# A change to a kernel

A Trainium2 kernel in Tile for eight cores. Each change is traced through the code before it is run; then its result is given, and at the end why.

## The inputs

From the reference program:

~~~python
D_MODEL = 1024
BATCH = 1
SEQ = 512
DEPTH = 1
N_BRANCH = 4
BRANCH_WIDTH = D_MODEL // 4
HEAD_DIM = 64
N_HEADS_SB = BRANCH_WIDTH // HEAD_DIM
N_HEADS_FOX = BRANCH_WIDTH // HEAD_DIM
D_CONV_A = BRANCH_WIDTH
D_SB = N_HEADS_SB * HEAD_DIM
D_FOX = N_HEADS_FOX * HEAD_DIM
D_CONF = BRANCH_WIDTH
CONV_A_WIDTH = 3
CONF_WIDTH = 31
Q_BLOCK = 128
D_IN_PROJ = 3 * D_CONV_A + 3 * D_SB + 3 * D_FOX + N_HEADS_FOX + 2 * D_CONF
N_GROUPS = 4
EXPERTS_PER_GROUP = 8
N_EXPERTS = N_GROUPS * EXPERTS_PER_GROUP
TOP_K_IN_GROUP = 2
D_EXPERT = D_MODEL // 4
EPS = 1e-6
kernel_name = "hybrid_gated_mixers_hmoe"
_drawn_inputs = setup_float32
def setup_float32(seed: int = 0) -> dict:
    key = jax.random.key(0)
    ks = jax.random.split(key, 24)
    f32 = jnp.float32
    def nrm(k, shape, fan_in):
        return jax.random.normal(k, shape, f32) * (fan_in ** -0.5)
    def gain(k, shape):
        return 1.0 + 0.02 * jax.random.normal(k, shape, f32)
    def small(k, shape):
        return 0.02 * jax.random.normal(k, shape, f32)
    return {
        "x": jax.random.normal(ks[0], (BATCH, SEQ, D_MODEL), f32),
        "mix_norm_g": gain(ks[1], (DEPTH, D_MODEL)),
        "w_in": nrm(ks[2], (DEPTH, D_MODEL, D_IN_PROJ), D_MODEL),
        "b_forget": jax.random.uniform(ks[3], (DEPTH, N_HEADS_FOX), f32, 1.0, 5.0),
        "conv_a_w": nrm(ks[4], (DEPTH, CONV_A_WIDTH, D_CONV_A), CONV_A_WIDTH),
        "conf_dw_w": nrm(ks[5], (DEPTH, CONF_WIDTH, D_CONF), CONF_WIDTH),
        "conf_dw_b": small(ks[6], (DEPTH, D_CONF)),
        "conf_ln_g": gain(ks[7], (DEPTH, D_CONF)),
        "conf_ln_b": small(ks[8], (DEPTH, D_CONF)),
        "w_branch": nrm(ks[9], (DEPTH, N_BRANCH, BRANCH_WIDTH, D_MODEL), BRANCH_WIDTH),
        "w_gate": nrm(ks[10], (DEPTH, N_BRANCH, D_MODEL, D_MODEL), D_MODEL),
        "b_gate": small(ks[11], (DEPTH, N_BRANCH, D_MODEL)),
        "w_out": nrm(ks[12], (DEPTH, D_MODEL, D_MODEL), D_MODEL),
        "ffn_norm_g": gain(ks[13], (DEPTH, D_MODEL)),
        "w_router_group": nrm(ks[14], (DEPTH, D_MODEL, N_GROUPS), D_MODEL),
        "w_router_expert": nrm(ks[15], (DEPTH, D_MODEL, N_GROUPS, EXPERTS_PER_GROUP), D_MODEL),
        "w_expert_gate": nrm(ks[16], (DEPTH, N_EXPERTS, D_MODEL, D_EXPERT), D_MODEL),
        "w_expert_up": nrm(ks[17], (DEPTH, N_EXPERTS, D_MODEL, D_EXPERT), D_MODEL),
        "w_expert_down": nrm(ks[18], (DEPTH, N_EXPERTS, D_EXPERT, D_MODEL), D_EXPERT),
        "final_norm_g": gain(ks[19], (D_MODEL,)),
    }
def setup_float32(seed=0):
    import zlib
    import numpy as np
    out = dict(_drawn_inputs(seed))
    spreads = {}
    factors = {'conf_dw_b': 2.875,
     'conf_ln_g': 4.015,
     'conf_ln_b': 11.432,
     'b_gate': 5.959,
     'final_norm_g': 7.978,
     'ffn_norm_g': 3.2}
    for name, (base, spread) in spreads.items():
        noise = np.random.default_rng([zlib.crc32(name.encode()), seed]).standard_normal(out[name].shape)
        drawn = base * np.exp(spread * noise) if base else spread * noise
        out[name] = __import__('jax').numpy.asarray(drawn.astype(out[name].dtype))
    for name, factor in factors.items():
        out[name] = (out[name] * factor).astype(out[name].dtype)
    return out
def setup_inputs():
    return {k: jnp.asarray(v).astype(jnp.bfloat16) for k, v in setup_float32(0).items()}
~~~

## The kernel

This version passes the check below.

~~~python
import numpy as np
import ml_dtypes
import concourse.bass as bass
import concourse.tile as tile
from concourse import mybir
from concourse.kernels.custom_comms.mesh import tile_mesh_allgather_device, tile_mesh_alltoall_device
BF = mybir.dt.bfloat16
F32 = mybir.dt.float32
FH = mybir.dt.float16
I32 = mybir.dt.int32
U16 = mybir.dt.uint16
A = mybir.ActivationFunctionType
OP = mybir.AluOpType
AX = mybir.AxisListType
RG = [list(range(8))]
EPS = 1e-6
NEG = -1.0e30
def input_shard_spec():
    ax = ("core_a", "core_b", "hbm")
    return {
        "w_gate": (None, None, None, ax),
        "b_gate": (None, None, ax),
        "w_branch": (None, None, None, ax),
        "conv_a_w": (None, None, ax),
        "conf_dw_w": (None, None, ax),
        "conf_dw_b": (None, ax),
        "conf_ln_g": (None, ax),
        "conf_ln_b": (None, ax),
        "w_expert_gate": (None, ax, None, None),
        "w_expert_up": (None, ax, None, None),
        "w_expert_down": (None, ax, None, None),
    }
def _tables():
    i = np.arange(128)
    bf = ml_dtypes.bfloat16
    ident = np.eye(128, dtype=np.float32)
    cb = np.concatenate([
        (i[:, None] < i[None, :]).astype(np.float32),
        np.where(i[None, :] > i[:, None], NEG, 0.0),
        (i[:, None] % 32 == np.arange(32)[None, :]).astype(np.float32),
        (i[:, None] < np.arange(64)[None, :]).astype(np.float32),
        np.ones((128, 128), np.float32),
    ], axis=1).astype(bf)
    cf = np.concatenate([
        ident,
        (i[:, None] % 64 == i[None, :] % 64).astype(np.float32),
        i[:, None].astype(np.float32),
        (i[:, None] % 32 == i[None, :] % 32).astype(np.float32),
    ], axis=1).astype(np.float32)
    pcb = np.zeros((8, 128, 576), np.float32)
    pcf = np.zeros((8, 128, 4), np.float32)
    for c in range(8):
        sb = 1.0 if c < 4 else 0.0
        fx = 1.0 - sb
        pcb[c, :, 0:128] = -sb * (i[:, None] >= i[None, :])
        pcb[c, :, 128:256] = -sb
        pcb[c, :, 256:384] = np.where(i[:, None] >= i[None, :], NEG, 0.0) if c < 4 else np.where(i[:, None] > i[None, :], NEG, 0.0)
        pcb[c, :, 384:448] = fx
        pcb[c, :, 448 + 64:576] = sb
        pcf[c, :, 0] = sb
        pcf[c, :, 1] = fx
        pcf[c, :, 2] = -fx
    return ident.astype(bf), cb, cf, pcb.astype(bf), pcf
def kernel(tc, ins, outs):
    nc = tc.nc
    out = outs[0]
    ident_np, cb_np, cf_np, pcb_np, pcf_np = _tables()
    t_ident = nc.inline_tensor(ident_np, name="tab_ident")
    t_cb = nc.inline_tensor(cb_np, name="tab_cb")
    t_cf = nc.inline_tensor(cf_np, name="tab_cf")
    t_pcb = nc.inline_tensor(pcb_np, name="tab_pcb")
    t_pcf = nc.inline_tensor(pcf_np, name="tab_pcf")
    xall_d = nc.dram_tensor("xall_d", [512, 1024], BF)
    eng = mybir.EngineType
    with tc.manual_schedule(engines={eng.PE, eng.Activation, eng.DVE, eng.SP}), tc.tile_pool(name="sb", bufs=1) as sb, tc.tile_pool(name="rot", bufs=6) as rot, tc.psum_pool(name="ps", bufs=1) as ps, \
            tc.psum_pool(name="psr", bufs=4) as psr:
        def mm_tile(dt=F32, shape=(128, 512)):
            return psr.tile(list(shape), dt, tag="mm", name="mm")
        def z_tile(b, dt=F32):
            return ps.tile([128, 512], dt, name=f"z{b}", tag=f"z{b}")
        ALIAS = {"yex": "wgt", "x2Tf": "sp0", "xg0": "xsa", "psend0": "xT", "psend1": "wcat", "recv0": "yall", "recv1": "prt", "oall0": "wo"}
        def S(shape, dt, name):
            return sb.tile(shape, dt, name=name, tag=ALIAS.get(name, name))
        def T(shape, dt, name):
            return rot.tile(shape, dt, name=name, tag="tmp")
        mult, add, sub = OP.mult, OP.add, OP.subtract
        V, G, C, PE = nc.vector, nc.gpsimd, nc.scalar, nc.tensor
        warm = S([128, 512], BF, "warm")
        V.memset(warm[:], 0.0)
        wcat = S([128, 8, 384], BF, "wcat")
        V.memset(wcat[:, :, 129:160], 0.0)
        xsa = S([128, 4, 1024], BF, "xsa")
        for t in range(0, 4, 2):
            nc.sync.dma_start(out=xsa[:, t:t + 2, :], in_=ins["x"][0, t * 128:(t + 2) * 128, :].rearrange("(t p) d -> p t d", p=128))
        xs = [xsa[:, t, :] for t in range(4)]
        ident = S([128, 128], BF, "ident")
        C.dma_start(out=ident[:], in_=t_ident[:])
        gm = S([128, 8], BF, "gm")
        C.dma_start(out=gm[:], in_=ins["mix_norm_g"][0].rearrange("(k p) -> p k", p=128))
        C.preload_act_table_set("natural_log_exp_and_others")
        pid = nc.sync.partition_id()
        w2 = ins["w_in"][0]
        hd = pid % 4
        base = (pid // 4) * 768 + hd * 64 + 768
        def wload(dst, src):
            nc.sync.dma_start(out=dst, in_=src)
        wload(wcat[:, :, 256:288], w2[:, bass.ds(pid * 32 + 2308, 32)].rearrange("(k p) c -> p k c", p=128))
        wload(wcat[:, :, 288:320], w2[:, bass.ds(pid * 32 + 2564, 32)].rearrange("(k p) c -> p k c", p=128))
        wload(wcat[:, :, 320:352], w2[:, bass.ds(pid * 32, 32)].rearrange("(k p) c -> p k c", p=128))
        wload(wcat[:, :, 352:384], w2[:, bass.ds(pid * 32 + 512, 32)].rearrange("(k p) c -> p k c", p=128))
        wload(wcat[:, :, 128:129], w2[:, bass.ds(hd + 2304, 1)].rearrange("(k p) c -> p k c", p=128))
        wload(wcat[:, :, 160:192], w2[:, bass.ds(pid * 32 + 256, 32)].rearrange("(k p) c -> p k c", p=128))
        wload(wcat[:, :, 192:256], w2[:, bass.ds(base + 512, 64)].rearrange("(k p) c -> p k c", p=128))
        wload(wcat[:, :, 0:64], w2[:, bass.ds(base, 64)].rearrange("(k p) c -> p k c", p=128))
        wload(wcat[:, :, 64:128], w2[:, bass.ds(base + 256, 64)].rearrange("(k p) c -> p k c", p=128))
        ph = S([128, 4], F32, "ph")
        G.memset(ph[:], -0.5)
        u4 = S([128, 544], FH, "u4")
        G.memset(u4[:], 0.0)
        dd = S([33, 512], BF, "dd")
        G.memset(dd[:], 0.0)
        bfg = S([1, 1], BF, "bfg")
        nc.sync.dma_start(out=bfg[:], in_=ins["b_forget"][0:1, bass.ds(hd, 1)])
        pcb = S([128, 576], BF, "pcb")
        nc.sync.dma_start(out=pcb[:], in_=t_pcb[bass.ds(pid, 1)].rearrange("a p f -> (a p) f"))
        pcf = S([128, 4], F32, "pcf")
        nc.sync.dma_start(out=pcf[:], in_=t_pcf[bass.ds(pid, 1)].rearrange("a p f -> (a p) f"))
        cdw = S([128, 8], BF, "cdw")
        G.memset(cdw[:], 0.0)
        for j in range(4):
            m = 8 if j < 3 else 7
            G.dma_start(out=cdw[32 * j:32 * j + 32, 0:m], in_=ins["conf_dw_w"][0, j::4, :].rearrange("m c -> c m"))
        cb = S([128, 480], BF, "cb")
        G.dma_start(out=cb[:], in_=t_cb[:])
        cfr = S([1, 96], BF, "cfr")
        for i, nm in enumerate(("conf_dw_b", "conf_ln_g", "conf_ln_b")):
            G.dma_start(out=cfr[:, i * 32:(i + 1) * 32], in_=ins[nm][0:1, :])
        caw = S([128, 3], BF, "caw")
        G.dma_start(out=caw[64:96, :], in_=ins["conv_a_w"][0].rearrange("w c -> c w"))
        cf = S([128, 385], F32, "cf")
        G.dma_start(out=cf[:], in_=t_cf[:])
        bgt = S([128, 4], BF, "bgt")
        G.dma_start(out=bgt[:], in_=ins["b_gate"][0].rearrange("g p -> p g"))
        wgt = S([128, 4, 8, 128], BF, "wgt")
        for g in range(4):
            nc.sync.dma_start(out=wgt[:, g], in_=ins["w_gate"][0, g].rearrange("(k p) f -> p k f", p=128))
        wbr = S([128, 8, 128], BF, "wbr")
        nc.sync.dma_start(out=wbr[64:96, :, :], in_=ins["w_branch"][0, 0].rearrange("(r p) f -> p r f", p=32))
        nc.sync.dma_start(out=wbr[0:64, 0:4, :], in_=ins["w_branch"][0, 1].rearrange("(h p) f -> p h f", p=64))
        nc.sync.dma_start(out=wbr[0:64, 4:8, :], in_=ins["w_branch"][0, 2].rearrange("(h p) f -> p h f", p=64))
        nc.sync.dma_start(out=wbr[96:128, :, :], in_=ins["w_branch"][0, 3].rearrange("(r p) f -> p r f", p=32))
        wo = S([128, 8, 1024], BF, "wo")
        for q in range(4):
            nc.sync.dma_start(out=wo[:, 2 * q:2 * q + 2, :], in_=ins["w_out"][0, 256 * q:256 * q + 256, :].rearrange("(k p) f -> p k f", p=128))
        xo = S([128, 512], BF, "xo")
        for n in range(2):
            nc.sync.dma_start(out=xo[64 * n:64 * n + 64, :], in_=ins["x"][0, bass.ds(pid * 64, 64), n * 512:(n + 1) * 512])
        g2 = S([128, 512], BF, "g2")
        for n in range(2):
            nc.sync.dma_start(out=g2[64 * n:64 * n + 64, :], in_=ins["ffn_norm_g"][0:1, n * 512:(n + 1) * 512].broadcast_to([64, 512]))
        g3 = S([128, 256], BF, "g3")
        for q in range(4):
            nc.sync.dma_start(out=g3[32 * q:32 * q + 32, :], in_=ins["final_norm_g"][q * 256:(q + 1) * 256].unsqueeze(0).broadcast_to([32, 256]))
        wrb = S([128, 8, 36], BF, "wrb")
        for n in range(2):
            nc.sync.dma_start(out=wrb[:, 4 * n:4 * n + 4, 0:4], in_=ins["w_router_group"][0, n * 512:(n + 1) * 512, :].rearrange("(p j) g -> p j g", j=4))
            nc.sync.dma_start(out=wrb[:, 4 * n:4 * n + 4, 4:36], in_=ins["w_router_expert"][0, n * 512:(n + 1) * 512].rearrange("(p j) g e -> p j (g e)", j=4))
        weg = S([128, 4, 8, 256], BF, "weg")
        weu = S([128, 4, 8, 256], BF, "weu")
        wed = S([128, 4, 2, 1024], BF, "wed")
        def load_expert(e):
            nc.sync.dma_start(out=weg[:, e], in_=ins["w_expert_gate"][0, e].rearrange("(k p) f -> p k f", p=128))
            nc.sync.dma_start(out=weu[:, e], in_=ins["w_expert_up"][0, e].rearrange("(k p) f -> p k f", p=128))
            nc.sync.dma_start(out=wed[:, e], in_=ins["w_expert_down"][0, e].rearrange("(k p) f -> p k f", p=128))
        for e in range(3):
            load_expert(e)
        identf = cf[:, 0:128]
        pairm = cf[:, 128:256]
        iop = cf[:, 256:257]
        quadm = cf[:, 257:385]
        msk01 = cb[:, 0:128]
        mqk = cb[:, 128:256]
        oh32 = cb[:, 256:288]
        tri64 = cb[0:64, 288:352]
        onesb = cb[:, 352:480]
        negtri = pcb[:, 0:128]
        negone = pcb[:, 128:256]
        madd = pcb[:, 256:384]
        ones1 = S([1, 512], F32, "ones1")
        G.memset(ones1[:], 1.0)
        acx = S([128, 514], FH, "acx")
        G.memset(acx[64:96, 0:2], 0.0)
        rstm = S([64, 4, 8], F32, "rstm")
        G.memset(rstm[:], 1.0)
        G.memset(rstm[:, :, 0:1], 0.0)
        epst = S([128, 1], F32, "epst")
        V.memset(epst[:], EPS)
        scr = S([128, 1], F32, "scr")
        def table_for(func, after):
            C.activation(scr[0:1, :], after, func)
        def warm_pe(b, n):
            wps = z_tile(b)
            for i in range(n):
                PE.matmul(wps[:], lhsT=warm[:, 0:128], rhs=warm[:], start=True, stop=True)
        tokf = S([128, 512], FH, "tokf")
        G.iota(tokf[:], pattern=[[1, 512]], base=0, channel_multiplier=0, allow_small_or_imprecise_dtypes=True)
        def rsq(dst, src, n):
            G.tensor_tensor(dst, src, ph[:, 0:n], op=OP.pow)
        warm_pe(3, 24)
        ssq = S([128, 4], F32, "ssq")
        lnr = S([128, 4], F32, "lnr")
        rcol = S([128, 4], F32, "rcol")
        dgr = S([128, 4, 128], FH, "dgr")
        gmf = S([128, 8], F32, "gmf")
        xps = [mm_tile() for k in range(4)] + [z_tile(k) for k in range(4)]
        for t in range(4):
            junk = T([128, 1024], BF, f"junk{t}")
            if t % 2 == 0:
                C.activation(junk[:], xs[t], A.Square, accum_out=ssq[:, t:t + 1])
            else:
                V.scalar_tensor_tensor(junk[:], xs[t], 1.0, xs[t], op0=mult, op1=mult, accum_out=ssq[:, t:t + 1])
                t0 = t - 1
                C.activation(lnr[:, t0:t0 + 2], ssq[:, t0:t0 + 2], A.Ln, scale=1.0 / 1024, bias=epst[:])
                C.activation(rcol[:, t0:t0 + 2], lnr[:, t0:t0 + 2], A.Exp, scale=-0.5)
                for tt in (t0, t0 + 1):
                    V.tensor_scalar_mul(dgr[:, tt, :], ident[:], rcol[:, tt:tt + 1])
                    for k in range(8):
                        PE.matmul(xps[k][:, tt * 128:(tt + 1) * 128], lhsT=xs[tt][:, k * 128:(k + 1) * 128], rhs=dgr[:, tt, :], start=True, stop=True)
                if t == 1:
                    V.tensor_copy(gmf[:], gm[:])
        table_for(A.Tanh, rcol[0:1, 3:4])
        ident16 = S([128, 128], FH, "ident16")
        G.tensor_copy(ident16[:], ident[:])
        xT = S([128, 8, 512], FH, "xT")
        for k in range(8):
            if k in (0, 2, 4, 6, 7):
                C.activation(xT[:, k, :], xps[k][:], A.Copy, scale=gmf[:, k:k + 1])
            else:
                V.tensor_scalar_mul(xT[:, k, :], xps[k][:], gmf[:, k:k + 1])
        def proj(c0):
            p = mm_tile()
            for k in range(8):
                PE.matmul(p[:], lhsT=wcat[:, k, c0:c0 + 128], rhs=xT[:, k, :], start=(k == 0), stop=(k == 7))
            return p
        cdwf = S([128, 8], F32, "cdwf")
        G.tensor_scalar_mul(cdwf[:], cdw[:], 0.5)
        dgw = S([128, 8, 32], FH, "dgw")
        G.tensor_mul(dgw[:], cdwf[:].unsqueeze(2).to_broadcast([128, 8, 32]), oh32.unsqueeze(1).to_broadcast([128, 8, 32]))
        dga = S([128, 3, 32], FH, "dga")
        G.tensor_mul(dga[64:96], caw[64:96, :].unsqueeze(2).to_broadcast([32, 3, 32]), oh32[64:96, :].unsqueeze(1).to_broadcast([32, 3, 32]))
        pu = proj(256)
        p2 = proj(128)
        p1 = proj(0)
        tg = T([32, 512], FH, "tg")
        C.activation(tg[:], pu[32:64, :], A.Tanh, scale=0.5)
        table_for(A.Softplus, tg[0:1, 0:1])
        V.scalar_tensor_tensor(u4[0:32, 32:544], tg[:], 1.0, pu[0:32, :], op0=add, op1=mult)
        for j in (1, 2, 3):
            e_ = G if j == 3 else V
            e_.tensor_copy(u4[32 * j:32 * j + 32, 32 - j:544 - j], u4[0:32, 32:544])
        ax = T([128, 512], FH, "ax")
        C.activation(ax[64:96, :], pu[64:96, :], A.Copy)
        V.tensor_mul(acx[64:96, 2:514], pu[96:128, :], ax[64:96, :])
        bfgn = S([1, 1], F32, "bfgn")
        G.tensor_scalar_mul(bfgn[:], bfg[:], -1.0)
        spf = S([1, 512], F32, "spf")
        C.activation(spf[:], p2[0:1, :], A.Softplus, scale=-1.0, bias=bfgn[:])
        vT = S([64, 512], FH, "vT")
        C.activation(vT[:], p2[64:128, :], A.Copy)
        ab = S([128, 512], FH, "ab")
        C.activation(ab[64:96, :], p2[32:64, :], A.Copy)
        drow = S([1, 512], F32, "drow")
        V.tensor_tensor_scan(drow[:], ones1[:], spf[:], 0.0, mult, add)
        qT = S([64, 512], FH, "qT")
        kT = S([64, 512], FH, "kT")
        C.activation(qT[:], p1[0:64, :], A.Copy, scale=0.125)
        V.tensor_copy(kT[:], p1[64:128, :])
        V.tensor_copy(dd[0:1, :], drow[:])
        V.tensor_sub(dd[32:33, :], drow[:], dd[0:1, :])
        cps = mm_tile()
        PE.matmul(cps[:, 128:192], lhsT=onesb[0:1, :], rhs=cfr[:, 32:96], start=True, stop=True)
        for t in range(4):
            for m in range(8):
                PE.matmul(cps[:, t * 32:(t + 1) * 32], lhsT=u4[:, 2 + 4 * m + t * 128:130 + 4 * m + t * 128], rhs=dgw[:, m, :], start=(m == 0), stop=False)
            PE.matmul(cps[:, t * 32:(t + 1) * 32], lhsT=onesb[0:1, :], rhs=cfr[:, 0:32], start=False, stop=True)
        zs, sp = [], []
        for b in range(4):
            z = z_tile(b)
            q0 = b * 128
            w = 512 - q0
            PE.matmul(z[:, 0:w], lhsT=kT[:, q0:q0 + 128], rhs=qT[:, q0:512], start=True, stop=False, skip_group_check=True)
            zs.append(z)
        gb = S([128, 64], F32, "gb")
        ucT = S([128, 4, 32], F32, "ucT")
        usq = S([128, 4, 32], F32, "usq")
        cpv = cps[:, 0:128].rearrange("p (t c) -> p t c", t=4)
        st = S([128, 4, 2], F32, "st")
        C.activation(usq[:], cpv, A.Square)
        V.tensor_reduce(st[:, :, 0:1].rearrange("p t o -> p (t o)"), cpv, axis=AX.X, op=add)
        V.tensor_reduce(st[:, :, 1:2].rearrange("p t o -> p (t o)"), usq[:], axis=AX.X, op=add)
        sta = S([128, 8, 8], F32, "sta")
        tile_mesh_allgather_device(tc, sta[:], st[:].rearrange("p t s -> p (t s)"), "R p f -> S p R f", replica_groups=RG)
        V.tensor_copy(ucT[:], cpv)
        V.tensor_scalar_mul(gb[:], cps[:, 128:192], 0.5)
        for b in range(4):
            w = 512 - b * 128
            s = S([128, 512], FH, f"sp{b}")
            C.activation(s[:, 0:w], zs[b][:, 0:w], A.Softplus)
            G.tensor_mul(s[:, 0:128], s[:, 0:128], msk01)
            sp.append(s)
        table_for(A.Exp, sp[3][0:1, 0:1])
        mcol = S([128, 4], F32, "mcol")
        dgm = S([128, 4, 128], BF, "dgm")
        pm_ = [mm_tile() for b in range(4)]
        for b in range(4):
            w = 128 * (b + 1)
            PE.matmul(pm_[b][:, 0:w], lhsT=qT[:, b * 128:(b + 1) * 128], rhs=kT[:, 0:w], start=True, stop=False, skip_group_check=True)
            PE.matmul(pm_[b][:, b * 128:w], lhsT=ident[:], rhs=mqk, start=False, stop=False, skip_group_check=True)
        for b in range(4):
            w = 128 * (b + 1)
            PE.matmul(pm_[b][:, 0:w], lhsT=onesb[0:33, :], rhs=dd[:, 0:w], start=False, stop=True, skip_group_check=True)
            V.reduce_max(mcol[:, b:b + 1], pm_[b][:, 0:w], axis=AX.X)
            V.tensor_scalar(dgm[:, b, :], ident[:], mcol[:, b:b + 1], pcf[:, 2:3], op0=mult, op1=mult)
        dps = mm_tile()
        for b in range(4):
            PE.matmul(dps[:, b:b + 1], lhsT=drow[:, b * 128:(b + 1) * 128], rhs=pcf[0:1, 1:2], start=True, stop=True)
        dcol = S([128, 4], F32, "dcol")
        V.tensor_copy(dcol[:], dps[:, 0:4])
        vaug = S([128, 4, 65], FH, "vaug")
        G.tensor_copy(vaug[:, :, 64:65].rearrange("p b o -> p (b o)"), pcf[:, 1:2].to_broadcast([128, 4]))
        vps = mm_tile(FH)
        for b in range(4):
            PE.transpose(vps[:, b * 64:(b + 1) * 64], vT[:, b * 128:(b + 1) * 128], ident16[0:64, 0:64])
        V.tensor_copy(vaug[:, :, 0:64], vps[:, 0:256].rearrange("p (b c) -> p b c", b=4))
        for b in range(4):
            z = zs[b]
            w = 512 - b * 128
            PE.matmul(z[:, 0:128], lhsT=ident[:], rhs=madd, start=False, stop=False, skip_group_check=True)
            for b2 in range(b + 1, 4):
                w2_ = 512 - b2 * 128
                PE.matmul(z[:, w - w2_:w], lhsT=negone, rhs=sp[b2][:, 0:w2_], start=False, stop=False, skip_group_check=True)
            PE.matmul(z[:, 0:w], lhsT=negtri, rhs=sp[b][:, 0:w], start=False, stop=False, skip_group_check=True)
        wts = []
        for b in range(4):
            z = zs[b]
            w = 512 - b * 128
            for i in range(b, 4):
                PE.matmul(z[:, (i - b) * 128:(i - b + 1) * 128], lhsT=onesb, rhs=dgm[:, i, :], start=False, stop=(i == 3), skip_group_check=True)
            wt = S([128, 512], FH, f"wt{b}")
            C.activation(wt[:, 0:w], z[:, 0:w], A.Exp, bias=dcol[:, b:b + 1])
            wts.append(wt)
        cap = mm_tile()
        for w in range(3):
            PE.matmul(cap[64:96, :], lhsT=dga[64:96, w, :], rhs=acx[64:96, w:w + 512], start=(w == 0), stop=(w == 2), tile_position=(64, 64))
        ysend = S([128, 512], FH, "ysend")
        sts = S([128, 4, 2], F32, "sts")
        V.tensor_reduce(sts[:].rearrange("p t s -> p (t s)"), sta[:].rearrange("p r f -> p f r"), axis=AX.X, op=add)
        nmu = S([128, 4], F32, "nmu")
        V.tensor_scalar_mul(nmu[:], sts[:, :, 0], -1.0 / 256)
        mu2 = S([128, 4], F32, "mu2")
        V.tensor_mul(mu2[:], nmu[:], nmu[:])
        var = S([128, 4], F32, "var")
        V.scalar_tensor_tensor(var[:], sts[:, :, 1], 1.0 / 256, mu2[:], op0=mult, op1=sub)
        V.tensor_scalar(var[:], var[:], 0.0, EPS, op0=OP.max, op1=add)
        rs0 = S([128, 4], F32, "rs0")
        rsq(rs0[:], var[:], 4)
        V.tensor_add(ucT[:], ucT[:], nmu[:].unsqueeze(2).to_broadcast([128, 4, 32]))
        V.tensor_mul(ucT[:], ucT[:], gb[:, 0:32].unsqueeze(1).to_broadcast([128, 4, 32]))
        V.tensor_mul(ysend[64:96, :], cap[64:96, :], ab[64:96, :])
        V.tensor_mul(ucT[:], ucT[:], rs0[:].unsqueeze(2).to_broadcast([128, 4, 32]))
        V.tensor_add(ucT[:], ucT[:], gb[:, 32:64].unsqueeze(1).to_broadcast([128, 4, 32]))
        sl = S([128, 4, 32], F32, "sl")
        C.activation(sl[:], ucT[:], A.Tanh)
        bgh = S([128, 4], F32, "bgh")
        G.tensor_scalar_mul(bgh[:], bgt[:], 0.5)
        th = []
        def gate(g, p):
            for k in range(8):
                PE.matmul(p[:], lhsT=wgt[:, g, k, :], rhs=xT[:, k, :], start=(k == 0), stop=(k == 7))
            thg = S([128, 512], FH, f"th{g}")
            C.activation(thg[:], p[:], A.Tanh, scale=0.5, bias=bgh[:, g:g + 1])
            th.append(thg)
        yq = mm_tile()
        yqv = yq[:].rearrange("p (b c) -> p b c", b=4)
        for i in range(4):
            for b in range(i + 1):
                PE.matmul(yqv[:, i, 0:65], lhsT=wts[b][:, (i - b) * 128:(i - b + 1) * 128], rhs=vaug[:, b, :], start=(b == 0), stop=(b == i))
        rq = S([128, 4], F32, "rq")
        V.tensor_scalar_add(rq[:], yqv[:, :, 64], pcf[:, 0:1])
        V.reciprocal(rq[:], rq[:])
        yh = S([128, 4, 64], FH, "yh")
        V.tensor_mul(yh[:], yqv[:, :, 0:64], rq[:].unsqueeze(2).to_broadcast([128, 4, 64]))
        yc = S([128, 4, 32], FH, "yc")
        V.scalar_tensor_tensor(yc[:], sl[:], 1.0, ucT[:], op0=add, op1=mult)
        gate(0, z_tile(0))
        yt = mm_tile(FH)
        for i in range(4):
            PE.transpose(yt[0:64, i * 128:(i + 1) * 128], yh[:, i, :], ident16[:])
        V.tensor_copy(ysend[0:64, :], yt[0:64, :])
        ytc = mm_tile()
        for t in range(4):
            PE.matmul(ytc[96:128, t * 128:(t + 1) * 128], lhsT=yc[:, t, :], rhs=ident16[:], start=True, stop=True, tile_position=(0, 96))
        V.tensor_copy(ysend[96:128, :], ytc[96:128, :])
        yall = S([128, 8, 512], FH, "yall")
        tile_mesh_allgather_device(tc, yall[:], ysend[:], "R p f -> S p R f", replica_groups=RG)
        for g in range(1, 4):
            gate(g, z_tile(g))
        pb_ = [z_tile(0), mm_tile(), mm_tile(), mm_tile()]
        for i in range(8):
            PE.matmul(pb_[0][:], lhsT=wbr[64:96, i, :], rhs=yall[64:96, i, :], start=(i == 0), stop=(i == 7), tile_position=(64, 0))
            PE.matmul(pb_[3][:], lhsT=wbr[96:128, i, :], rhs=yall[96:128, i, :], start=(i == 0), stop=(i == 7), tile_position=(96, 0))
        for i in range(8):
            PE.matmul(pb_[1 + i // 4][:], lhsT=wbr[0:64, i, :], rhs=yall[0:64, i, :], start=(i % 4 == 0), stop=(i % 4 == 3), tile_position=(0, 0))
        prt = S([128, 4, 512], FH, "prt")
        for g in (0, 3, 1, 2):
            V.scalar_tensor_tensor(prt[:, g, :], th[g][:], 1.0, pb_[g][:], op0=add, op1=mult)
        V.tensor_add(prt[:, 0, :], prt[:, 0, :], prt[:, 3, :])
        V.tensor_add(prt[:, 1, :], prt[:, 1, :], prt[:, 2, :])
        hT = S([128, 8, 64], FH, "hT")
        V.tensor_add(hT[:].rearrange("p s t -> p (s t)"), prt[:, 0, :], prt[:, 1, :])
        hall = S([128, 8, 64], FH, "hall")
        tile_mesh_alltoall_device(tc, hall[:], hT[:], replica_groups=RG)
        po = mm_tile()
        for r in range(8):
            for n in range(2):
                PE.matmul(po[64 * n:64 * n + 64, :], lhsT=hall[:, r, :], rhs=wo[:, r, n * 512:(n + 1) * 512], start=(r == 0), stop=(r == 7), tile_position=(0, 64 * n), skip_group_check=True)
        x2 = S([128, 512], F32, "x2")
        V.scalar_tensor_tensor(x2[:], po[:], 0.5, xo[:], op0=mult, op1=add)
        xr = S([128, 2, 256], F32, "xr")
        for h in range(2):
            for q in range(4):
                nc.sync.dma_start(out=xr[32 * q:32 * q + 32, h, :], in_=x2[64 * (q // 2) + 32 * h:64 * (q // 2) + 32 * h + 32, (q % 2) * 256:(q % 2) * 256 + 256])
        for tl in (weg, weu, wed):
            V.tensor_copy(tl[0:1, 3, 0, 0:1], x2[0:1, 0:1])
        load_expert(3)
        def rms_scale(src, nm, mat, w):
            jk = T([128, w], F32, "jk" + nm)
            sq = S([128, 1], F32, "sq" + nm)
            C.activation(jk[:], src[:], A.Square, accum_out=sq[:])
            pp = mm_tile()
            PE.matmul(pp[:, 0:1], lhsT=mat, rhs=sq[:], start=True, stop=True)
            ms_ = S([128, 1], F32, "ms" + nm)
            V.tensor_scalar(ms_[:], pp[:, 0:1], 1.0 / 1024, EPS, op0=mult, op1=add)
            rr_ = S([128, 1], F32, "rr" + nm)
            rsq(rr_[:], ms_[:], 1)
            return rr_
        x2g = S([128, 512], F32, "x2g")
        V.tensor_mul(x2g[:], x2[:], g2[:])
        r2 = rms_scale(x2, "a", pairm, 512)
        tps = mm_tile()
        x2gv = x2g[:].rearrange("q (p j) -> q j p", j=4)
        for j in range(4):
            PE.transpose(tps[:, j * 128:(j + 1) * 128], x2gv[:, j, :], identf)
        xn2 = S([128, 512], BF, "xn2")
        V.tensor_scalar_mul(xn2[:], x2g[:], r2[:])
        x2Tf = S([128, 4, 2, 64], F32, "x2Tf")
        C.copy(x2Tf[:].rearrange("p j n t -> p (j n t)"), tps[:])
        tile_mesh_allgather_device(tc, xall_d[:].rearrange("(r t) (n f) -> n t r f", r=8, n=2), xn2[:], "R (n t) f -> S n t R f", sizes={"n": 2}, replica_groups=RG)
        wrf = S([128, 8, 36], F32, "wrf")
        G.tensor_copy(wrf[:], wrb[:])
        pr = mm_tile()
        for n in range(2):
            for j in range(4):
                k = 4 * n + j
                PE.matmul(pr[0:64, 0:36], lhsT=x2Tf[:, j, n, :], rhs=wrf[:, k, :], start=(k == 0), stop=(k == 7))
        lg = S([64, 36], F32, "lg")
        V.tensor_scalar_mul(lg[:], pr[0:64, 0:36], r2[0:64, :])
        gx = S([64, 1], F32, "gx")
        V.reduce_max(gx[:], lg[:, 0:4], axis=AX.X)
        ngx = S([64, 1], F32, "ngx")
        V.tensor_scalar_mul(ngx[:], gx[:], -1.0)
        eg4 = S([64, 4], F32, "eg4")
        sg = S([64, 1], F32, "sg")
        C.activation(eg4[:], lg[:, 0:4], A.Exp, bias=ngx[:], accum_out=sg[:])
        off = S([64, 4], F32, "off")
        V.tensor_scalar(off[:], lg[:, 0:4], gx[:], 1.0, op0=OP.is_ge, op1=sub)
        me = S([64, 32], F32, "me")
        V.scalar_tensor_tensor(me[:].rearrange("p (g e) -> p g e", g=4), off[:].unsqueeze(2).to_broadcast([64, 4, 8]), 1.0e30, lg[:, 4:36].rearrange("p (g e) -> p g e", g=4), op0=mult, op1=add)
        m8 = S([64, 8], F32, "m8")
        V.max(m8[:], me[:])
        mk = S([64, 32], BF, "mk")
        V.tensor_scalar(mk[:], me[:], m8[:, 1:2], 0.0, op0=OP.is_ge, op1=add)
        pp2 = mm_tile()
        PE.matmul(pp2[0:64, 0:32], lhsT=tri64, rhs=mk[:], start=True, stop=True)
        PE.matmul(pp2[0:64, 32:64], lhsT=onesb[0:64, 0:64], rhs=mk[:], start=True, stop=True)
        nl1 = S([64, 1], F32, "nl1")
        V.tensor_scalar_mul(nl1[:], m8[:, 0:1], -1.0)
        we = S([64, 32], F32, "we")
        C.activation(we[:], me[:], A.Exp, bias=nl1[:])
        pl = S([64, 8, 3, 4], F32, "pl")
        pm = S([64, 32], F32, "pm")
        V.scalar_tensor_tensor(pm[:], pp2[0:64, 0:32], 1000.0, mk[:], op0=add, op1=mult)
        V.scalar_tensor_tensor(pl[:, :, 1, :], pm[:].rearrange("p (s e) -> p s e", s=8), -1000.0, pp2[0:64, 32:64].rearrange("p (s e) -> p s e", s=8), op0=add, op1=sub)
        V.tensor_copy(pl[:, :, 2, :], pp2[0:64, 32:64].rearrange("p (s e) -> p s e", s=8))
        cu = S([64, 32], F32, "cu")
        den = S([64, 1], F32, "den")
        V.scalar_tensor_tensor(cu[:], me[:], m8[:, 1:2], we[:], op0=OP.is_ge, op1=mult, accum_out=den[:])
        V.tensor_mul(den[:], den[:], sg[:])
        V.reciprocal(den[:], den[:])
        V.tensor_scalar_mul(pl[:, :, 0, :], cu[:].rearrange("p (s e) -> p s e", s=8), den[:])
        rc = S([64, 8, 3, 4], F32, "rc")
        tile_mesh_alltoall_device(tc, rc[:].rearrange("p r a e -> p r (a e)"), pl[:].rearrange("p r a e -> p r (a e)"), replica_groups=RG)
        pf = S([64, 4, 8], F32, "pf")
        cnt = S([64, 4, 8], F32, "cnt")
        V.tensor_copy(cnt[:], rc[:, :, 2, :].rearrange("p r e -> p e r"))
        V.tensor_tensor_scan(pf[:].rearrange("p e r -> p (e r)"), rstm[:].rearrange("p e r -> p (e r)"), cnt[:].rearrange("p e r -> p (e r)"), 0.0, mult, add)
        pq = S([64, 8, 2, 4], FH, "pq")
        V.tensor_add(pq[:, :, 0, :], rc[:, :, 1, :], pf[:].rearrange("p e r -> p r e"))
        V.tensor_copy(pq[:, :, 1, :], rc[:, :, 0, :])
        idc = S([128, 4], F32, "idc")
        idx = S([128, 4], I32, "idx")
        sw = S([128, 4, 512], BF, "sw")
        pbs, xgs = [], []
        for e in range(4):
            pb = z_tile(e)
            for r in range(8):
                PE.matmul(pb[:, r * 64:(r + 1) * 64], lhsT=pq[:, r, 0, e:e + 1].to_broadcast([64, 128]), rhs=ident16[0:64, 0:64], start=True, stop=True)
            jk5 = T([128, 512], F32, "jk5")
            V.scalar_tensor_tensor(jk5[:], pb[:], iop, tokf[:], op0=OP.is_equal, op1=mult, accum_out=idc[:, e:e + 1])
            V.tensor_copy(idx[:, e:e + 1], idc[:, e:e + 1])
            pbs.append(pb)
            xg = S([128, 1024], BF, f"xg{e}")
            G.indirect_dma_start(xg[:], None, xall_d[:], bass.IndirectOffsetOnAxis(idx[:, e:e + 1], 0))
            xgs.append(xg)
        cbc = S([128, 4, 512], BF, "cbc")
        for e in range(4):
            pc = mm_tile()
            for r in range(8):
                PE.matmul(pc[:, r * 64:(r + 1) * 64], lhsT=pq[:, r, 1, e:e + 1].to_broadcast([64, 128]), rhs=ident16[0:64, 0:64], start=True, stop=True)
            C.copy(cbc[:, e, :], pc[:])
            V.scalar_tensor_tensor(sw[:, e, :], pbs[e][:], iop, cbc[:, e, :], op0=OP.is_equal, op1=mult)
        table_for(A.Silu, cbc[0:1, 3, 0:1])
        yex = S([128, 4, 1024], BF, "yex")
        def stage_x(e):
            xtp = mm_tile(BF, (128, 1024))
            xgT = S([128, 8, 128], BF, f"xgT{e}")
            for k in range(8):
                PE.transpose(xtp[:, k * 128:(k + 1) * 128], xgs[e][:, k * 128:(k + 1) * 128], ident[:])
            V.tensor_copy(xgT[:, 0:4].rearrange("p k s -> p (k s)"), xtp[:, 0:512])
            C.copy(xgT[:, 4:8].rearrange("p k s -> p (k s)"), xtp[:, 512:1024])
            return xgT
        def stage_in(e, xgT):
            pgu = mm_tile()
            for m in range(4):
                wsrc = weg if m < 2 else weu
                c0 = (m % 2) * 128
                for k in range(8):
                    PE.matmul(pgu[:, m * 128:(m + 1) * 128], lhsT=wsrc[:, e, k, c0:c0 + 128], rhs=xgT[:, k, :], start=(k == 0), stop=(k == 7))
            sgl = T([128, 256], F32, "sgl")
            C.activation(sgl[:], pgu[:, 0:256], A.Silu)
            hid = S([128, 2, 128], BF, f"hid{e}")
            V.tensor_mul(hid[:].rearrange("p m s -> p (m s)"), pgu[:, 256:512], sgl[:])
            return hid
        def stage_out(e, hid):
            for n in range(2):
                py = mm_tile()
                for m in range(2):
                    PE.matmul(py[:], lhsT=hid[:, m, :], rhs=wed[:, e, m, n * 512:(n + 1) * 512], start=(m == 0), stop=(m == 1))
                if n == 0:
                    C.copy(yex[:, e, 0:512], py[:])
                else:
                    V.tensor_copy(yex[:, e, 512:1024], py[:])
        xt = [stage_x(0), stage_x(1)]
        hids = [stage_in(0, xt[0])]
        for e in range(1, 4):
            if e + 1 < 4:
                xt.append(stage_x(e + 1))
            hids.append(stage_in(e, xt[e]))
            stage_out(e - 1, hids[e - 1])
        stage_out(3, hids[3])
        recvs = []
        for h in range(2):
            psend = S([128, 8, 256], BF, f"psend{h}")
            for s2 in range(4):
                pcm = mm_tile() if s2 % 2 else z_tile(s2 + h)
                for si in range(2):
                    s = 2 * s2 + si
                    for e in range(4):
                        for q in range(4):
                            PE.matmul(pcm[32 * q:32 * q + 32, si * 256:si * 256 + 256], lhsT=sw[:, e, s * 64 + 32 * h:s * 64 + 32 * h + 32], rhs=yex[:, e, q * 256:(q + 1) * 256], start=(e == 0), stop=(e == 3), tile_position=(0, 32 * q), skip_group_check=True)
                dst = psend[:, 2 * s2:2 * s2 + 2, :].rearrange("p s f -> p (s f)")
                if s2 % 2 == 0:
                    C.copy(dst, pcm[:])
                else:
                    V.tensor_copy(dst, pcm[:])
            recv = S([128, 8, 256], BF, f"recv{h}")
            tile_mesh_alltoall_device(tc, recv[:], psend[:], replica_groups=RG)
            recvs.append(recv)
        for h in range(2):
            pf2 = mm_tile()
            for r in range(8):
                PE.matmul(pf2[:, 0:256], lhsT=ident[:], rhs=recvs[h][:, r, :], start=(r == 0), stop=(r == 7))
            fin = S([128, 256], F32, f"fin{h}")
            V.tensor_add(fin[:], pf2[:, 0:256], xr[:, h, :])
            r3 = rms_scale(fin, f"b{h}", quadm, 256)
            of = S([128, 256], BF, f"of{h}")
            V.scalar_tensor_tensor(of[:], fin[:], r3[:], g3[:], op0=mult, op1=mult)
            oall = S([128, 8, 256], BF, f"oall{h}")
            tile_mesh_allgather_device(tc, oall[:], of[:], "R p f -> S p R f", replica_groups=RG)
            ov = out[0].rearrange("(r h t) (q f) -> h q t r f", r=8, h=2, q=4)
            for q in range(4):
                nc.sync.dma_start(out=ov[h, q], in_=oall[32 * q:32 * q + 32])
~~~

## The check

Each version is built for the chip and then run in the instruction-level simulator with its race detector on. The run must end, and the outputs must be finite and agree with the reference within bounds. A version can fail by a data race, a semaphore race, a deadlock, NaN or inf, wrong values, a read of memory that it has not written, or a refusal by the build. The simulator fills memory that was never written with NaN and refuses most reads of bytes that still belong to an earlier tile. Tile gives a tile its slot at its first write; tiles of one tag take their slots in the order in which the code first writes them, while other ready work may be reordered; a deadlock over slots is found when the kernel is built.

## Change 1, to the kernel above

~~~diff
--- before.py
+++ after.py
@@ -150,30 +150,22 @@
         nc.sync.dma_start(out=wbr[0:64, 4:8, :], in_=ins["w_branch"][0, 2].rearrange("(h p) f -> p h f", p=64))
         nc.sync.dma_start(out=wbr[96:128, :, :], in_=ins["w_branch"][0, 3].rearrange("(r p) f -> p r f", p=32))
         wo = S([128, 8, 1024], BF, "wo")
-        for q in range(4):
-            nc.sync.dma_start(out=wo[:, 2 * q:2 * q + 2, :], in_=ins["w_out"][0, 256 * q:256 * q + 256, :].rearrange("(k p) f -> p k f", p=128))
         xo = S([128, 512], BF, "xo")
         for n in range(2):
             nc.sync.dma_start(out=xo[64 * n:64 * n + 64, :], in_=ins["x"][0, bass.ds(pid * 64, 64), n * 512:(n + 1) * 512])
-        g2 = S([128, 512], BF, "g2")
-        for n in range(2):
-            nc.sync.dma_start(out=g2[64 * n:64 * n + 64, :], in_=ins["ffn_norm_g"][0:1, n * 512:(n + 1) * 512].broadcast_to([64, 512]))
-        g3 = S([128, 256], BF, "g3")
-        for q in range(4):
-            nc.sync.dma_start(out=g3[32 * q:32 * q + 32, :], in_=ins["final_norm_g"][q * 256:(q + 1) * 256].unsqueeze(0).broadcast_to([32, 256]))
-        wrb = S([128, 8, 36], BF, "wrb")
-        for n in range(2):
-            nc.sync.dma_start(out=wrb[:, 4 * n:4 * n + 4, 0:4], in_=ins["w_router_group"][0, n * 512:(n + 1) * 512, :].rearrange("(p j) g -> p j g", j=4))
-            nc.sync.dma_start(out=wrb[:, 4 * n:4 * n + 4, 4:36], in_=ins["w_router_expert"][0, n * 512:(n + 1) * 512].rearrange("(p j) g e -> p j (g e)", j=4))
         weg = S([128, 4, 8, 256], BF, "weg")
         weu = S([128, 4, 8, 256], BF, "weu")
         wed = S([128, 4, 2, 1024], BF, "wed")
-        def load_expert(e):
+        def poke(dst, src):
+            V.tensor_copy(dst, src)
+        def load_wo():
+            for q in range(4):
+                nc.sync.dma_start(out=wo[:, 2 * q:2 * q + 2, :], in_=ins["w_out"][0, 256 * q:256 * q + 256, :].rearrange("(k p) f -> p k f", p=128))
+        def load_gu(e):
             nc.sync.dma_start(out=weg[:, e], in_=ins["w_expert_gate"][0, e].rearrange("(k p) f -> p k f", p=128))
             nc.sync.dma_start(out=weu[:, e], in_=ins["w_expert_up"][0, e].rearrange("(k p) f -> p k f", p=128))
+        def load_dn(e):
             nc.sync.dma_start(out=wed[:, e], in_=ins["w_expert_down"][0, e].rearrange("(k p) f -> p k f", p=128))
-        for e in range(3):
-            load_expert(e)
         identf = cf[:, 0:128]
         pairm = cf[:, 128:256]
         iop = cf[:, 256:257]
@@ -222,12 +214,12 @@
                 t0 = t - 1
                 C.activation(lnr[:, t0:t0 + 2], ssq[:, t0:t0 + 2], A.Ln, scale=1.0 / 1024, bias=epst[:])
                 C.activation(rcol[:, t0:t0 + 2], lnr[:, t0:t0 + 2], A.Exp, scale=-0.5)
-                for tt in (t0, t0 + 1):
-                    V.tensor_scalar_mul(dgr[:, tt, :], ident[:], rcol[:, tt:tt + 1])
-                    for k in range(8):
-                        PE.matmul(xps[k][:, tt * 128:(tt + 1) * 128], lhsT=xs[tt][:, k * 128:(k + 1) * 128], rhs=dgr[:, tt, :], start=True, stop=True)
                 if t == 1:
                     V.tensor_copy(gmf[:], gm[:])
+        for tt in range(4):
+            V.tensor_scalar_mul(dgr[:, tt, :], ident[:], rcol[:, tt:tt + 1])
+            for k in range(8):
+                PE.matmul(xps[k][:, tt * 128:(tt + 1) * 128], lhsT=xs[tt][:, k * 128:(k + 1) * 128], rhs=dgr[:, tt, :], start=True, stop=True)
         table_for(A.Tanh, rcol[0:1, 3:4])
         ident16 = S([128, 128], FH, "ident16")
         G.tensor_copy(ident16[:], ident[:])
@@ -277,6 +269,19 @@
         V.tensor_copy(kT[:], p1[64:128, :])
         V.tensor_copy(dd[0:1, :], drow[:])
         V.tensor_sub(dd[32:33, :], drow[:], dd[0:1, :])
+        g2 = S([128, 512], BF, "g2")
+        for n in range(2):
+            G.dma_start(out=g2[64 * n:64 * n + 64, :], in_=ins["ffn_norm_g"][0:1, n * 512:(n + 1) * 512].broadcast_to([64, 512]))
+        g3 = S([128, 256], BF, "g3")
+        for q in range(4):
+            G.dma_start(out=g3[32 * q:32 * q + 32, :], in_=ins["final_norm_g"][q * 256:(q + 1) * 256].unsqueeze(0).broadcast_to([32, 256]))
+        g2c = S([128, 8], BF, "g2c")
+        for n in range(2):
+            G.dma_start(out=g2c[:, 4 * n:4 * n + 4], in_=ins["ffn_norm_g"][0, n * 512:(n + 1) * 512].rearrange("(p j) -> p j", j=4))
+        wrb = S([128, 8, 36], BF, "wrb")
+        for n in range(2):
+            G.dma_start(out=wrb[:, 4 * n:4 * n + 4, 0:4], in_=ins["w_router_group"][0, n * 512:(n + 1) * 512, :].rearrange("(p j) g -> p j g", j=4))
+            G.dma_start(out=wrb[:, 4 * n:4 * n + 4, 4:36], in_=ins["w_router_expert"][0, n * 512:(n + 1) * 512].rearrange("(p j) g e -> p j (g e)", j=4))
         cps = mm_tile()
         PE.matmul(cps[:, 128:192], lhsT=onesb[0:1, :], rhs=cfr[:, 32:96], start=True, stop=True)
         for t in range(4):
@@ -300,6 +305,8 @@
         V.tensor_reduce(st[:, :, 1:2].rearrange("p t o -> p (t o)"), usq[:], axis=AX.X, op=add)
         sta = S([128, 8, 8], F32, "sta")
         tile_mesh_allgather_device(tc, sta[:], st[:].rearrange("p t s -> p (t s)"), "R p f -> S p R f", replica_groups=RG)
+        poke(wo[0:1, 0, 0:1], st[0:1, 0, 0:1])
+        load_wo()
         V.tensor_copy(ucT[:], cpv)
         V.tensor_scalar_mul(gb[:], cps[:, 128:192], 0.5)
         for b in range(4):
@@ -311,7 +318,8 @@
         table_for(A.Exp, sp[3][0:1, 0:1])
         mcol = S([128, 4], F32, "mcol")
         dgm = S([128, 4, 128], BF, "dgm")
-        pm_ = [mm_tile() for b in range(4)]
+        pma, pmb, pmc = mm_tile(), mm_tile(), mm_tile()
+        pm_ = [pma[:, 0:128], pma[:, 128:384], pmb[:, 0:384], pmc[:]]
         for b in range(4):
             w = 128 * (b + 1)
             PE.matmul(pm_[b][:, 0:w], lhsT=qT[:, b * 128:(b + 1) * 128], rhs=kT[:, 0:w], start=True, stop=False, skip_group_check=True)
@@ -321,17 +329,6 @@
             PE.matmul(pm_[b][:, 0:w], lhsT=onesb[0:33, :], rhs=dd[:, 0:w], start=False, stop=True, skip_group_check=True)
             V.reduce_max(mcol[:, b:b + 1], pm_[b][:, 0:w], axis=AX.X)
             V.tensor_scalar(dgm[:, b, :], ident[:], mcol[:, b:b + 1], pcf[:, 2:3], op0=mult, op1=mult)
-        dps = mm_tile()
-        for b in range(4):
-            PE.matmul(dps[:, b:b + 1], lhsT=drow[:, b * 128:(b + 1) * 128], rhs=pcf[0:1, 1:2], start=True, stop=True)
-        dcol = S([128, 4], F32, "dcol")
-        V.tensor_copy(dcol[:], dps[:, 0:4])
-        vaug = S([128, 4, 65], FH, "vaug")
-        G.tensor_copy(vaug[:, :, 64:65].rearrange("p b o -> p (b o)"), pcf[:, 1:2].to_broadcast([128, 4]))
-        vps = mm_tile(FH)
-        for b in range(4):
-            PE.transpose(vps[:, b * 64:(b + 1) * 64], vT[:, b * 128:(b + 1) * 128], ident16[0:64, 0:64])
-        V.tensor_copy(vaug[:, :, 0:64], vps[:, 0:256].rearrange("p (b c) -> p b c", b=4))
         for b in range(4):
             z = zs[b]
             w = 512 - b * 128
@@ -340,6 +337,17 @@
                 w2_ = 512 - b2 * 128
                 PE.matmul(z[:, w - w2_:w], lhsT=negone, rhs=sp[b2][:, 0:w2_], start=False, stop=False, skip_group_check=True)
             PE.matmul(z[:, 0:w], lhsT=negtri, rhs=sp[b][:, 0:w], start=False, stop=False, skip_group_check=True)
+        dps = mm_tile()
+        for b in range(4):
+            PE.matmul(dps[:, b:b + 1], lhsT=drow[:, b * 128:(b + 1) * 128], rhs=pcf[0:1, 1:2], start=True, stop=True)
+        dcol = S([128, 4], F32, "dcol")
+        V.tensor_copy(dcol[:], dps[:, 0:4])
+        vaug = S([128, 4, 65], FH, "vaug")
+        G.tensor_copy(vaug[:, :, 64:65].rearrange("p b o -> p (b o)"), pcf[:, 1:2].to_broadcast([128, 4]))
+        vps = mm_tile(FH)
+        for b in range(4):
+            PE.transpose(vps[:, b * 64:(b + 1) * 64], vT[:, b * 128:(b + 1) * 128], ident16[0:64, 0:64])
+        V.tensor_copy(vaug[:, :, 0:64], vps[:, 0:256].rearrange("p (b c) -> p b c", b=4))
         wts = []
         for b in range(4):
             z = zs[b]
@@ -380,6 +388,7 @@
             thg = S([128, 512], FH, f"th{g}")
             C.activation(thg[:], p[:], A.Tanh, scale=0.5, bias=bgh[:, g:g + 1])
             th.append(thg)
+        gate(0, mm_tile())
         yq = mm_tile()
         yqv = yq[:].rearrange("p (b c) -> p b c", b=4)
         for i in range(4):
@@ -392,7 +401,6 @@
         V.tensor_mul(yh[:], yqv[:, :, 0:64], rq[:].unsqueeze(2).to_broadcast([128, 4, 64]))
         yc = S([128, 4, 32], FH, "yc")
         V.scalar_tensor_tensor(yc[:], sl[:], 1.0, ucT[:], op0=add, op1=mult)
-        gate(0, z_tile(0))
         yt = mm_tile(FH)
         for i in range(4):
             PE.transpose(yt[0:64, i * 128:(i + 1) * 128], yh[:, i, :], ident16[:])
@@ -403,6 +411,9 @@
         V.tensor_copy(ysend[96:128, :], ytc[96:128, :])
         yall = S([128, 8, 512], FH, "yall")
         tile_mesh_allgather_device(tc, yall[:], ysend[:], "R p f -> S p R f", replica_groups=RG)
+        poke(weg[0:1, 0, 0, 0:1], ysend[96:97, 0:1])
+        load_gu(0)
+        load_dn(0)
         for g in range(1, 4):
             gate(g, z_tile(g))
         pb_ = [z_tile(0), mm_tile(), mm_tile(), mm_tile()]
@@ -418,6 +429,10 @@
         V.tensor_add(prt[:, 1, :], prt[:, 1, :], prt[:, 2, :])
         hT = S([128, 8, 64], FH, "hT")
         V.tensor_add(hT[:].rearrange("p s t -> p (s t)"), prt[:, 0, :], prt[:, 1, :])
+        poke(weg[0:1, 1, 0, 0:1], hT[0:1, 0, 0:1])
+        load_gu(1)
+        load_dn(1)
+        warm_pe(1, 8)
         hall = S([128, 8, 64], FH, "hall")
         tile_mesh_alltoall_device(tc, hall[:], hT[:], replica_groups=RG)
         po = mm_tile()
@@ -430,9 +445,6 @@
         for h in range(2):
             for q in range(4):
                 nc.sync.dma_start(out=xr[32 * q:32 * q + 32, h, :], in_=x2[64 * (q // 2) + 32 * h:64 * (q // 2) + 32 * h + 32, (q % 2) * 256:(q % 2) * 256 + 256])
-        for tl in (weg, weu, wed):
-            V.tensor_copy(tl[0:1, 3, 0, 0:1], x2[0:1, 0:1])
-        load_expert(3)
         def rms_scale(src, nm, mat, w):
             jk = T([128, w], F32, "jk" + nm)
             sq = S([128, 1], F32, "sq" + nm)
@@ -444,20 +456,18 @@
             rr_ = S([128, 1], F32, "rr" + nm)
             rsq(rr_[:], ms_[:], 1)
             return rr_
-        x2g = S([128, 512], F32, "x2g")
-        V.tensor_mul(x2g[:], x2[:], g2[:])
         r2 = rms_scale(x2, "a", pairm, 512)
         tps = mm_tile()
-        x2gv = x2g[:].rearrange("q (p j) -> q j p", j=4)
+        x2v = x2[:].rearrange("q (p j) -> q j p", j=4)
         for j in range(4):
-            PE.transpose(tps[:, j * 128:(j + 1) * 128], x2gv[:, j, :], identf)
+            PE.transpose(tps[:, j * 128:(j + 1) * 128], x2v[:, j, :], identf)
         xn2 = S([128, 512], BF, "xn2")
-        V.tensor_scalar_mul(xn2[:], x2g[:], r2[:])
+        V.scalar_tensor_tensor(xn2[:], x2[:], r2[:], g2[:], op0=mult, op1=mult)
         x2Tf = S([128, 4, 2, 64], F32, "x2Tf")
         C.copy(x2Tf[:].rearrange("p j n t -> p (j n t)"), tps[:])
         tile_mesh_allgather_device(tc, xall_d[:].rearrange("(r t) (n f) -> n t r f", r=8, n=2), xn2[:], "R (n t) f -> S n t R f", sizes={"n": 2}, replica_groups=RG)
         wrf = S([128, 8, 36], F32, "wrf")
-        G.tensor_copy(wrf[:], wrb[:])
+        G.tensor_mul(wrf[:], wrb[:], g2c[:].unsqueeze(2).to_broadcast([128, 8, 36]))
         pr = mm_tile()
         for n in range(2):
             for j in range(4):
@@ -498,6 +508,8 @@
         V.tensor_mul(den[:], den[:], sg[:])
         V.reciprocal(den[:], den[:])
         V.tensor_scalar_mul(pl[:, :, 0, :], cu[:].rearrange("p (s e) -> p s e", s=8), den[:])
+        poke(weg[0:1, 2, 0, 0:1], pl[0:1, 0, 0, 0:1])
+        load_gu(2)
         rc = S([64, 8, 3, 4], F32, "rc")
         tile_mesh_alltoall_device(tc, rc[:].rearrange("p r a e -> p r (a e)"), pl[:].rearrange("p r a e -> p r (a e)"), replica_groups=RG)
         pf = S([64, 4, 8], F32, "pf")
@@ -522,6 +534,10 @@
             xg = S([128, 1024], BF, f"xg{e}")
             G.indirect_dma_start(xg[:], None, xall_d[:], bass.IndirectOffsetOnAxis(idx[:, e:e + 1], 0))
             xgs.append(xg)
+        poke(wed[0:1, 2, 0, 0:1], idc[0:1, 3:4])
+        load_dn(2)
+        load_gu(3)
+        load_dn(3)
         cbc = S([128, 4, 512], BF, "cbc")
         for e in range(4):
             pc = mm_tile()
~~~

### Trace

1. The diff, in order:
 - The loads of `wo`, `g2`, `g3`, `wrb` and the experts leave the SP preamble; `poke`, `load_wo`, `load_gu` and `load_dn` are defined.
 - The `dgr` scaling and the `xps` matmuls move after the `ssq` loop.
 - `g2`, `g3`, the new `g2c` [128, 8] and `wrb` load from GpSimd.
 - `load_wo` follows the `sta` allgather.
 - `pm_` shrinks from four PSUM tiles of tag `mm` to three, with `b = 0` and `b = 1` both in `pma`.
 - `dps`, `dcol`, `vaug` and `vps` move below the z matmuls.
 - `gate(0)` takes an `mm` tile, before `yq`.
 - Pokes and expert loads are spread out; `warm_pe(1, 8)` is added.
 - `x2g` goes; `xn2` is one instruction; the router weights take `g2c`.

2. `xps` hunk. DVE order is now ssq 1, `gmf`, ssq 3, `dgr` 0 to 3; PE reads `dgr[:, tt, :]` after each write. `rcol` columns 0 and 1 come from t = 1, columns 2 and 3 from t = 3, all written before the new loop. Nothing reads `xps` before the loop ends. Closed.

3. Are all expert bytes loaded before use? `load_gu` runs for 0, 1, 2, 3 and `load_dn` for 0, 1, 2, 3, all in the code before `stage_in(0)`. Each poke writes one element which the following DMA overwrites: `weg[0:1, 1, 0, 0:1]` lies inside `weg[:, 1]`, and `wed[0:1, 2, 0, 0:1]` inside `wed[:, 2]`. Tile orders that overlap. `load_dn(0)` has no poke and needs none. `wo` is poked, then its four quarters cover k = 0 to 7 before `po`; `oall0` takes that tag much later. Poke sources `st`, `ysend` row 96, `hT`, `pl` and `idc` are all written above their pokes; `ysend[96:97]` by the copy from `ytc`. Closed.

4. Could SP hang behind a poke? Each gated load waits for a DVE copy whose source depends only on work earlier in the code. The `xr` DMAs stand after the load of expert 1 and wait for `x2`; `hT` precedes `x2`. No cycle shows.

5. Router algebra. `x2v` gives d = 4p + j within half n, so `x2Tf[p, j, n, t]` holds x2 at 512n + 4p + j. `wrb[p, 4n+j]` holds that row of the weights, and `g2c[:, 4n:4n+4]` with `"(p j) -> p j"`, j = 4, holds that gain. The product matches the former `x2g` path, and `r2` still multiplies `lg`. `xn2` = x2·r2·g2, with legal SBUF operands on DVE. Closed.

6. Slots of tag `mm`, four. After `pu, p2, p1, cps` come `pma, pmb, pmc, dps, vps, cap, gate0, yq, yt, ytc`. `dps` takes a slot free after `gb` is copied; `vps` follows the reduces on `pma`; `gate0` follows the reduce on `pmc`; `yq` follows `dcol`; `ytc` follows the multiply that reads `cap`. Each releasing reader precedes its waiter in the code. `warm_pe(1, 8)` takes `z1` after `gate(1)`'s Tanh, and the later `z_tile(1)` only waits for PE. No cycle.

7. `pma`: two accumulation groups in one 2 KiB bank. `pma[:, 0:128]` is bytes 0 to 511 and `pma[:, 128:384]` is bytes 512 to 1535. The first loop by hand:
 - b = 0: `start=True` writes columns 0 to 127; the mask matmul adds `mqk`.
 - b = 1: `start=True` writes columns 128 to 383 on all four quadrants; the mask is added to columns 256 to 383.
 - b = 2 and b = 3 use `pmb` and `pmc` alone.
 The second loop issues `lhsT=onesb[0:33, :], rhs=dd[:, 0:w], start=False` into b = 0. Is its group still open with bits set?

8. The Trainium skill's PSUM page says a first matmul clears the written bits of the whole 2 KiB bank over the quadrants it writes, and that a second open group's first matmul makes the earlier group's next matmul overwrite, with no error. The b = 1 start covers partitions 0 to 127, so the bits of columns 0 to 127 are clear. The `dd` matmul for b = 0 therefore overwrites: q·k and the mask are lost and only D_k stays. `skip_group_check=True` stands on these matmuls, so that group check does not stop it. Group b = 1 keeps its own bits and is right; b = 2 and b = 3 are right.

9. Does the loss matter? `mcol[:, 0]` becomes the maximum of D_k over k = 0 to 127. `drow` is a running sum of softplus values, so this is D_127 for every query of block 0, in place of max over k ≤ i of (q·k + D_k). For the forget heads (cores 4 to 7), `dgm` holds −m, added to z, then `A.Exp` with bias `dcol` = D_k. The row is normalised by column 64 of `vaug`, so a shift of m cancels unless the range ends.

10. Range. `wt` is `FH`. For query 0 the only unmasked key gives q·k + D_0 − D_127. Fp16 reaches zero below about e^−17. The logit is roughly N(0, 1) plus a bias drawn from 1 to 5, and softplus of its negative averages about 0.4 at bias 1, 0.18 at bias 2 and 0.08 at bias 3. D_127 is then about 52, 23 and 10. A head with bias under about 2.3 makes row 0 all zeros. In those rows `rq` = 0 + `pcf[:, 0:1]` = 0, `V.reciprocal` gives inf, and `yh` = 0·inf = NaN. With four uniform draws, at least one bias lies under 2.3 about four times in five. If all four lie higher, the shift cancels and values stay close.

11. Is a bank conflict possible in `pma`, with DVE reducing b = 0 while PE writes b = 1? Both are one tile and Tile serialises same-bank pairs of two engines. Closed.

12. Weighing. Loads, pokes, slots and router algebra close. One fault stands: the b = 1 start in `pma` clears the bits of the open b = 0 group on every schedule. Its effect is a stabiliser too large by up to D_127, which underflows fp16 rows and divides by zero for a head with a small forget bias. The drawn biases are not printed, so a harmless outcome remains possible. The forecast is NaN or inf from `rq` on a forget-head core.

Verdict before the run: it produces NaN or inf (chance of passing: 27 in 100).

### Result

The version produced NaN or inf.

~~~text
concourse.bass_interp.WorkerFailure: Worker process crashed during simulation: 5 (exit code 1), 8 (exit code 1)
Worker 5 raised bass_rust.NonfiniteError: rq_564 has 704 nonfinite elements, 2.1484375%
(The other workers' errors are in this exception's `raised`, and on stderr.)
~~~

## Trying a fix

Step 8 found this fault, and step 10 its effect. Worker 5 is a forget-head core, and `rq_564` is the reciprocal tile that step 10 names; 2.1484375% of its 512 elements is 11. The repair must spare the open `b = 0` group's bits: one start for `pma`.

~~~diff
--- before.py
+++ after.py
@@ -323,5 +323,5 @@
         for b in range(4):
             w = 128 * (b + 1)
-            PE.matmul(pm_[b][:, 0:w], lhsT=qT[:, b * 128:(b + 1) * 128], rhs=kT[:, 0:w], start=True, stop=False, skip_group_check=True)
+            PE.matmul(pm_[b][:, 0:w], lhsT=qT[:, b * 128:(b + 1) * 128], rhs=kT[:, 0:w], start=(b != 1), stop=False, skip_group_check=True)
             PE.matmul(pm_[b][:, b * 128:w], lhsT=ident[:], rhs=mqk, start=False, stop=False, skip_group_check=True)
         for b in range(4):
~~~

The `b = 0` start clears the bank on all four quadrants, so the first `b = 1` matmul finds columns 128 to 383 clear and overwrites them, while columns 0 to 127 keep their bits for `dd`. PE queue order keeps that start first. No tile is added. The remaining risk is a second fault among the moved loads, hidden by the early stop; the trace closes those, so a pass is likely. Chance of passing: 88 in 100.

The patched version passed the check.

The pass confirms that one start for `pma` ends the NaN, and shows no second fault; the patched version was not run on a chip. It cures the fault and keeps the three-tile packing and both loops, giving up nothing. A fourth `mm` tile would also mend it, but take back the packing. In "2.1484375% of its 512 elements", the message's total is 32768, `rq` broadcast to [128, 4, 64]: 704 / 64 = 11.

## Why change 1 failed

The rule comes from the Trainium skill's PSUM page: where two groups with disjoint columns are open at once in a bank and quadrants, only the first matmul issued there may clear the written bits; the later group then finds its own bits clear and overwrites. Before the change each b had its own `mm_tile()`, so no start reached another group's bank.

A chip would be harmed as well: the page measured this overwrite on trn2, without an error, and the division by zero follows from the code (not run).

The trace in hindsight. The forecast was right. Step 8 decided it, and steps 9 and 10 carried it to `rq`. Step 10 rested on an estimate, because the drawn forget biases are not printed. The result settles that doubt for the forget head that worker 5 runs, where 11 rows are nonfinite. Step 12's reserve that a harmless outcome "remains possible" is closed too. The trace named no second fault, and the patched version passed without one.

To carry over. When a change packs two accumulation groups into one PSUM bank on the same quadrants, check that the first group's last matmul is issued before the next group's `start=True`, or that, with disjoint columns, only the first matmul issued there has `start=True`, or, on trn2, that the region is zeroed first and no matmul there has `start=True`, above all where `skip_group_check=True` stands.
